# A change to a kernel

A Trainium2 kernel in raw Bass. Each change is traced through the code before it is run; then its result is given, and at the end why.

## The inputs

From the reference program:

~~~python
D_MODEL = 1024
BATCH = 1
SEQ = 2048
DEPTH = 1
CHUNK = 64
Q_BLOCK = 128
MLA_HEADS = 8
MLA_NOPE = 64
MLA_ROPE = 32
MLA_V = 64
MLA_Q_RANK = 256
MLA_KV_RANK = 128
ROPE_THETA = 10000.0
D_MLA = MLA_HEADS * MLA_V
HG_HEADS = 4
HG_DK = 128
HG_DV = 128
D_HG = HG_HEADS * HG_DV
D_MIX = D_MLA + D_HG
IN_SIZES = (MLA_Q_RANK, MLA_KV_RANK, MLA_ROPE, HG_HEADS * HG_DK, HG_HEADS * HG_DV, HG_HEADS * HG_DK, HG_HEADS * HG_DV)
IN_COLS = sum(IN_SIZES)
N_GROUPS = 4
EXPERTS_PER_GROUP = 8
N_EXPERTS = N_GROUPS * EXPERTS_PER_GROUP
TOP_K = 2
D_EXPERT = 512
MOE_BLOCK = 128
RMS_EPS = 1e-6
LN_EPS = 1e-5
ALPHA = (2.0 * DEPTH) ** 0.25
BETA = (8.0 * DEPTH) ** -0.25
kernel_name = "hybrid_mla_hgrn2_hiermoe_deepnorm"
~~~

The reference program's inputs, by name, type and shape:

~~~text
x: float32 [1, 2048, 1024]
positions: int32 [1, 2048]
w_in: float32 [1, 1024, 2464]
q_norm_g: float32 [1, 256]
w_uq: float32 [1, 256, 768]
kv_norm_g: float32 [1, 128]
w_ukv: float32 [1, 128, 1024]
mla_out_g: float32 [1, 512]
hg_lb_logits: float32 [2, 512]
hg_norm_g: float32 [1, 128]
w_out: float32 [1, 1024, 1024]
ln1_g: float32 [1, 1024]
ln1_b: float32 [1, 1024]
w_router_group: float32 [1, 1024, 4]
b_router_group: float32 [1, 4]
w_router_expert: float32 [1, 1024, 32]
b_router_expert: float32 [1, 32]
w1: float32 [1, 32, 1024, 512]
w3: float32 [1, 32, 1024, 512]
w2: float32 [1, 32, 512, 1024]
ln2_g: float32 [1, 1024]
ln2_b: float32 [1, 1024]
~~~

## The kernel

This version passes the check below. Parts that the changes do not touch are left out, as marked.

~~~python
from contextlib import ExitStack
import numpy as np
import concourse.bass as bass
from concourse import mybir
F32 = mybir.dt.float32
I32 = mybir.dt.int32
U32 = mybir.dt.uint32
F32R = mybir.dt.float32r
ALU = mybir.AluOpType
ACT = mybir.ActivationFunctionType
AX = mybir.AxisListType.X
P = 128
SEQ, DM = 2048, 1024
KT = DM // P
Q_RANK, KV_RANK, ROPE = 256, 128, 32
NOPE, VD, HEADS = 64, 64, 8
# ... lines 17 to 31 left out
C = 32
# ... lines 33 to 46 left out
        self.op, self.cell, self.sem = op, cell, sem
# ... lines 48 to 57 left out
def shape_constants():
    c = {}
    c["ident"] = np.eye(P, dtype=np.float32)
    s = np.arange(P)
    c["causal"] = ((s[:, None] <= s[None, :]) & (s[:, None] // C == s[None, :] // C)).astype(np.float32)
    c["before"] = (s[:, None] < s[None, :]).astype(np.float32)
    col = np.zeros((P, 8), np.float32)
    freq = (np.float32(10000.0) ** (-(np.arange(0, ROPE, 2, dtype=np.float32) / np.float32(ROPE)))).astype(np.float32)
    j = s % 64
    col[:, C_INVF] = freq[j % 16]
    col[:, C_TURN] = np.where(j < 32, 0.25, 0.0)
    col[:, C_RAD] = np.where(j < 32, np.pi / 2, 0.0)
    col[:, C_SIGN] = np.where((j >= 32) & (j < 48), -1.0, 1.0)
    col[:, C_REPS] = RMS_EPS
    col[:, C_LEPS] = LN_EPS
    col[:, C_PAD] = SEQ + 1 + s
# ... lines 74 to 82 stand in the diff
    row[:, R_GROUP:R_GROUP + NE] = np.arange(NE) // EPG
    row[:, R_BLOCK:R_BLOCK + P] = np.arange(P)
    c["rows"] = row
    c["token"] = (np.arange(NT)[None, :] * P + s[:, None]).astype(np.float32)
    c["restart"] = np.tile((np.arange(HG * SPAN) % C != 0).astype(np.float32), (P, 1))
    return c
def lay_out(inputs):
    a = {n: np.asarray(v) for n, v in inputs.items()}
    cols = np.concatenate([np.arange(416), np.arange(400, 416), np.arange(384, 400), np.arange(416, 2464)])
    column = lambda v: np.ascontiguousarray(v.reshape(-1, P).T)
    a["w_in"] = np.ascontiguousarray(a["w_in"][0][:, cols])
    for n in ("q_norm_g", "kv_norm_g", "hg_norm_g"):
        a[n] = column(a[n][0])
    a["mla_out_g"] = column(a["mla_out_g"][0])
# ... lines 97 to 103 stand in the diff
    a["hg_lb_logits"] = np.ascontiguousarray(a["hg_lb_logits"].reshape(2, HG, P).transpose(2, 0, 1))
    return a
def phase_0(nc, t, d):
    with ExitStack() as ctx:
        sb = lambda name, shape, dt=F32: ctx.enter_context(nc.sbuf_tensor(name, shape, dt))
        sem = lambda name: ctx.enter_context(nc.semaphore(name))
        pos_i = sb("pos_i", [P, SEQ], I32)
        ang = sb("ang", [P, SEQ])
        turns = sb("turns", [P, SEQ])
# ... lines 113 to 116 left out
        loaded = sem("const_loaded")
        steps = sem("dve0_steps")
        act_steps = sem("act0_steps")
        with nc.Block() as block:
            @block.sync
# ... lines 122 to 128 stand in the diff
                ):
                    sp.dma_start(dst, src).then_inc(loaded, 16)
                sp.dma_start(t["xt"][:], d["x"][0].rearrange("(s i p) n -> s p i n", p=P, i=2)[0]).then_inc(t["x_loaded"], 16)
# ... lines 132 to 138 stand in the diff
                nc.scalar.activation(lbe[:], lbl[:], ACT.Exp).then_inc(act_steps, 1)
                act.wait_ge(steps, 15)
                nc.scalar.activation(t["trig"][:], ang[:], ACT.Sin).then_inc(act_steps, 1)
            @block.vector
            def _(v):
                n = [0]
                def step(ins, after=True):
# ... lines 146 to 152 stand in the diff
                step(v.tensor_tensor(lbm[:], lbl[:, 0, :], lbl[:, 1, :], ALU.max))
                step(v.tensor_tensor(lbl[:, 0, :], lbl[:, 0, :], lbm[:], ALU.subtract))
                step(v.tensor_tensor(lbl[:, 1, :], lbl[:, 1, :], lbm[:], ALU.subtract))
                col = lambda c: t["cols"][:, c:c + 1]
                step(v.tensor_scalar(ang[:], ang[:], col(C_INVF), None, ALU.mult))
                step(v.tensor_scalar(turns[:], ang[:], 1.0 / (2 * np.pi), col(C_TURN), ALU.mult, ALU.add))
# ... lines 159 to 171 left out
                step(v.tensor_scalar(t["trig"][:], t["trig"][:], col(C_SIGN), None, ALU.mult))
def phase_a(nc, t, d):
    with ExitStack() as ctx:
        sb = lambda name, shape, dt=F32: ctx.enter_context(nc.sbuf_tensor(name, shape, dt))
        sems = []
        def sem(name):
            sems.append(nc.alloc_semaphore(name))
            return sems[-1]
        psum = lambda name: ctx.enter_context(nc.psum_tensor(name, [P, 512], F32))
# ... lines 181 to 213 left out
        k_turned = sem("k_turned"); kt_ready = sem("kt_ready"); a_done = sem("a_done"); a_ready = sem("a_ready")
# ... lines 215 to 219 left out
        with nc.Block() as block:
            @block.sync
            def _(sp):
                def span(m, last):
                    if not last:
                        sp.wait_ge(x_turned, m * 4 + 4)
                        sp.dma_start(xt[:], xd[m + 1]).then_inc(x_loaded, 16)
                    sp.wait_ge(r_steps, m * 3 + 3)
                    sp.dma_start(rT[:, :, bass.ds(m * SPAN, SPAN)], ot[:]).then_inc(stored, 16)
                span(0, False)
                with sp.Fori(1, NS - 1) as m:
                    span(m, False)
                span(NS - 1, True)
                sp.wait_ge(stored, 16 * NS)
            @block.tensor
            def _(pe):
# ... lines 236 to 264 left out
                def span(m, last):
# ... lines 266 to 331 left out
                    if not last:
                        pe.wait_ge(a_ready, m * 2 + 2)
# ... lines 334 to 336 left out
                    def update(c):
# ... lines 338 to 340 left out
                        for h in range(HG):
                            ins = pe.matmul(UB[c % 2][:, h * P:(h + 1) * P], kt[j * C:(j + 1) * C, i, h, :],
                                            vt[j * C:(j + 1) * C, i, h * P:(h + 1) * P], start=True, stop=True,
                                            tile_position=(j * C, 0))
# ... lines 345 to 355 left out
                    for c in range(NC):
                        i, j = divmod(c, P // C)
                        if j == 0:
                            pe.wait_ge(a_ready, m * 2 + 1 + i)
# ... lines 360 to 378 left out
            def _(act):
                def xT_part(m):
                    for n in range(0, 4, 2):
                        act.wait_ge(x_turned, m * 4 + 1 + n)
                        nc.scalar.copy(xT[:, 2 * n:2 * n + 2, :], B[(2 + n) % 4][:].rearrange("p (k n) -> p k n", k=2)).then_inc(xT_act, 1)
                xT_part(0)
                def span(m, last):
# ... lines 386 to 415 left out
                    for n, (p, b) in enumerate(((15, 2), (17, 0), (18, 1))):
                        act.wait_ge(projected, m * 18 + p)
                        nc.scalar.copy(cqr[:, n, :], B[b][:, 0:SPAN]).then_inc(c_raw, 1)
# ... lines 419 to 427 left out
                    for i in range(2):
                        act.wait_ge(k_turned, m * 2 + 1 + i)
                        nc.scalar.copy(kt[:, i], B[i][:].rearrange("p (h n) -> p h n", h=HG)).then_inc(kt_ready, 1)
                    since(act, stored, m * 16)
                    act.wait_ge(scaled, m * 3 + 3)
                    for i in range(2):
                        act.wait_ge(inter_done, m * NC + (i + 1) * NC // 2)
                        o = OB[i][:].rearrange("p (h n) -> p h n", h=HG)
                        nc.scalar.copy(ot[:, :, i * P:(i + 1) * P], o).then_inc(o_ready, 1)
# ... lines 437 to 446 left out
            def _(pool):
                nc.gpsimd.memset(state[:, 1], 0.0).then_inc(init, 1)
                nc.gpsimd.memset(lmx[:, :, NC:NC + 1], 0.0).then_inc(init, 1)
            @block.vector
            def _(v):
# ... lines 452 to 457 left out
                def span(m, last):
# ... lines 459 to 497 left out
                    v.tensor_tensor(t["krp"][0:64, bass.ds(m * SPAN, SPAN)], B[3][0:64, 0:SPAN],
                                    t["trig"][0:64, bass.ds(m * SPAN, SPAN)], ALU.mult).then_inc(kr_ready, 1)
# ... lines 500 to 502 left out
                    for i in range(2):
                        v.wait_ge(a_done, m * 2 + 1 + i)
                        v.scalar_tensor_tensor(am[:, i], B[2 + i][:].rearrange("p (h n) -> p h n", h=HG), 3.0e38,
                                               t["causal"][:].unsqueeze(1).broadcast_to([P, HG, P]),
                                               ALU.min, ALU.mult).then_inc(a_ready, 1)
# ... lines 508 to 522 left out
                    v.scalar_tensor_tensor(t["ckvn"][:, bass.ds(m * SPAN, SPAN)], cqr[:, 0, :], t["gkv"][:, 0:1],
# ... lines 524 to 539 left out
HEAD_STEPS = [list(range(NQ)) if h % 2 == 0 else list(range(NQ))[::-1] for h in range(HEADS)]
STEPS_B = [(h, q) for h in range(HEADS) for q in HEAD_STEPS[h]]
NI = len(STEPS_B)
PIECES = [[(2 * q + i) // 4 + 1 for i in range(2)] for _, q in STEPS_B]
EXP_AT = [[sum(map(sum, PIECES[:n])) + i * PIECES[n][0] for i in range(2)] for n in range(NI)]
UNIT_AT = [sum(q + 1 for _, q in STEPS_B[:n]) for n in range(NI + 1)]
UNITS = [(n, g) for n in range(NI) for g in range(STEPS_B[n][1] + 1)]
NU = len(UNITS)
LAG, RING, FOLD_LAG = 4, 6, 2
FOLD_SLOT = {UNIT_AT[n + 1] - 1 + LAG + FOLD_LAG: n for n in range(NI)}
# ... lines 550 to 560 stand in the diff
    if q > 3 or h + 1 == HEADS:
        return []
    pieces = prep_of(h + 1)
# ... lines 564 to 567 left out
def slots_in(n, i):
    if n == 0:
        return range(0)
    if n > NI:
        return range(NU, SLOTS) if i == 0 else range(0)
# ... lines 573 to 575 left out
def bank_order():
    order = [("prep", p) for p in prep_of(0)]
    for n in range(NI):
        for i in range(2):
            order += [("score", (n, i, j)) for j in range(PIECES[n][i])] + [("prep", p) for p in prep_in(n, i)]
# ... lines 581 to 588 stand in the diff
        sb = lambda name, shape, dt=F32: ctx.enter_context(nc.sbuf_tensor(name, shape, dt))
# ... lines 590 to 599 stand in the diff
        oT = sb("oT", [P, 2, 2 * P])
        a = sb("a_out", [P, 4, 2, VD])
        mx = sb("mx", [P, 4, 4])
        mxa = sb("mxa", [P, 2 * NI])
        nmx = sb("nmx", [P, 2 * NI])
        rsum = sb("rsum", [P, 2 * NI, 4])
# ... lines 606 to 613 stand in the diff
        o_copied = sem("o_copied"); o_folded = sem("o_folded"); cleared = sem("cleared"); rs_ready = sem("rs_ready"); rin_ready = sem("rin_ready")
        a_ready = sem("out_ready"); a_stored = [sem(f"out_stored{i}") for i in range(4)]
        wq_d = d["w_uq"].rearrange("g (k p) x c -> g p k x c", p=P)
        wkv_d = d["w_ukv"]
# ... lines 618 to 620 left out
        def width(n, i, j):
            return min(512, (2 * STEPS_B[n][1] + i + 1) * P - j * 512)
        def pair_halves(n, g):
            return ((0, 0), (0, 1), (1, 1)) if g == STEPS_B[n][1] else ((0, 0), (0, 1), (1, 0), (1, 1))
        with nc.Block() as block:
            @block.sync
            def _(sp):
                def weights(g):
                    if g > 1:
# ... lines 630 to 636 stand in the diff
                for name, src in (("ga", d["mla_out_g"]), ("wr", d["w_router"].rearrange("(k p) n -> p k n", p=P)),
                                  ("rb", d["b_router"].broadcast_to([P, NG + NE]))):
                    sp.dma_start(t[name][:], src).then_inc(t["c_loaded"], 16)
                for n, (h, q) in enumerate(STEPS_B):
                    if n % (2 * NQ) == NQ - 1 and 1 < h // 2 + 1 < HEADS // 2:
                        weights(h // 2 + 1)
                    sp.wait_ge(a_ready, n + 1)
                    sp.dma_start(ad[q, :, :, h * VD:(h + 1) * VD], a[:, n % 4]).then_inc(a_stored[n % 4], 16)
                for i in range(4):
                    sp.wait_ge(a_stored[i], 16 * NI // 4)
# ... lines 647 to 654 stand in the diff
                        pe.wait_ge(rope_copied, 2 * e + 2)
                        return S[e]
                    kind, who = S_ORDER[e - 4]
                    if kind == "score":
                        n, i, j = who
                        pe.wait_ge(exp_done, EXP_AT[n][i] + j + 1)
                    elif who[0] == "q":
# ... lines 662 to 668 stand in the diff
                def project(p):
                    kind, h, c = p
                    x, g = h % 2, h // 2 % 2
                    at = slice(c * 512, (c + 1) * 512)
                    if c == 0 and x == 0 and kind == "k":
# ... lines 674 to 680 stand in the diff
                    else:
                        for i in range(4):
                            ins = pe.matmul(b[:, i * P:(i + 1) * P], t["ckvn"][:, (4 * c + i) * P:(4 * c + i + 1) * P],
                                            wv[:, g], start=True, stop=True)
                    ins.then_inc(prep, 1)
                def score(n, i):
# ... lines 687 to 711 stand in the diff
                    ins.then_inc(turned, 1)
# ... lines 713 to 722 stand in the diff
                        pe.wait_ge(v_lo, V_AT[at + 1])
                    pe.wait_ge(t_hi, u + 1)
                    pe.wait_ge(t_lo, u + 1)
                    for m, (kk, w) in enumerate(((0, ph), (1, ph), (1, pl), (0, pl))):
                        narrow = kk == 1 and g == q
                        o = out[:, P:2 * P] if narrow else out
                        at = slice(2 * P, 3 * P) if narrow else slice(kk * 2 * P, (kk + 1) * 2 * P)
                        ins = pe.matmul(o, v[:, 2 * g + kk], w[:, u % RING, at], start=(g == 0 and m == 0), stop=(g == q and m == 3))
# ... lines 731 to 739 stand in the diff
                for n in range(NI + 2):
                    for i in range(2):
# ... lines 742 to 745 left out
                        for s in slots_in(n, i):
                            if s < NU:
                                turn(s)
                            if LAG <= s < NU + LAG:
                                weigh(s - LAG)
                            if s in FOLD_SLOT:
                                fold(FOLD_SLOT[s])
            @block.scalar
            def _(act):
# ... lines 755 to 770 stand in the diff
                                           b[:].rearrange("p (i x c) -> p x i c", i=4, x=2)[:, x]).then_inc(v_hi, 1)
                def exp(n, i, j):
# ... lines 773 to 779 left out
                    nc.scalar.activation(probs(n, i)[:, j * 512:j * 512 + w], S[S_AT["score", (n, i, j)] % 4][:, 0:w], ACT.Exp, scale=SCALE,
                                         bias=nmx[:, tile:tile + 1], accum_out=rsum[:, tile, j:j + 1]).then_inc(exp_done, 1)
                def cast(u):
                    act.wait_ge(turned, u + 1)
# ... lines 784 to 795 stand in the diff
                    for i in range(2):
                        slots = slots_in(n, i)
                        pieces = PIECES[n][i] if n < NI else 0
                        for k in range(max(len(slots), pieces)):
                            if k < len(slots):
                                if slots[k] < NU:
                                    cast(slots[k])
                                if slots[k] in COPY_SLOT:
                                    copy_o(COPY_SLOT[slots[k]])
                            if k < pieces:
                                exp(n, i, k)
# ... lines 807 to 812 stand in the diff
                def rope(p):
# ... lines 814 to 820 stand in the diff
                    v.wait_ge(v_hi, V_AT[PREP_NO[p] + 1])
                    for x in range(2):
                        rows = vs[:, (h + x) % 3, 4 * c:4 * c + 4]
                        v.tensor_tensor(rows[:, :, VD:2 * VD], b[:].rearrange("p (i x c) -> p x i c", i=4, x=2)[:, x],
                                        rows[:, :, 0:VD].bitcast(F32), ALU.subtract).then_inc(v_lo, 1)
# ... lines 826 to 830 left out
                def peak(n, i):
                    tile, pieces, part = 2 * n + i, PIECES[n][i], EXP_AT[n][i]
                    for j in range(pieces):
                        b, w = S[S_AT["score", (n, i, j)] % 4], width(n, i, j)
                        v.wait_ge(scored, part + j + 1)
# ... lines 836 to 841 left out
                    v.wait_ge(mx_all, tile + 1)
                    v.tensor_scalar(nmx[:, tile:tile + 1], mxa[:, tile:tile + 1], -SCALE, None, ALU.mult).then_inc(nmx_ready, 1)
# ... lines 844 to 863 stand in the diff
                for n in range(NI + 2):
                    for i in range(2):
                        if n < NI:
                            peak(n, i)
                            for p in prep_in(n, i):
                                ready(p)
# ... lines 870 to 875 stand in the diff
    with ExitStack() as ctx:
        sb = lambda name, shape, dt=F32: ctx.enter_context(nc.sbuf_tensor(name, shape, dt))
        sem = lambda name: ctx.enter_context(nc.semaphore(name))
        psum = lambda name, n=512: ctx.enter_context(nc.psum_tensor(name, [P, n], F32))
# ... lines 880 to 897 left out
        A = [psum(f"cA{i}") for i in range(1)]
        M = [psum(f"cM{i}") for i in range(4)]
        H = [psum(f"cH{i}") for i in range(2)]
# ... lines 901 to 913 left out
        w_loaded = [sem(f"wo_loaded{i}") for i in range(4)]
# ... lines 915 to 921 left out
        with nc.Block() as block:
            @block.sync
            def _(sp):
                sp.dma_start(rts[:], rT[:, :, 0:2 * P]).then_inc(r_loaded, 16)
                sp.dma_start(ap[:], ad[0]).then_inc(a_loaded, 16)
                w = d["w_out"][0].rearrange("(k p) n -> p k n", p=P)
                for n, k in enumerate(W_ORDER):
                    if n >= 4:
                        sp.wait_ge(wl_ready, n - 3)
                    sp.dma_start(words(n), w[:, k]).then_inc(w_loaded[n % 4], 16)
                sp.dma_start(xs[:], xd[0]).then_inc(x_loaded, 16)
                sp.dma_start(g1[:], d["ln1_g"].broadcast_to([P, DM])).then_inc(g_loaded, 16)
                sp.dma_start(b1[:], d["ln1_b"].broadcast_to([P, DM])).then_inc(g_loaded, 16)
                def step(m, last):
                    if not last:
                        sp.wait_ge(a_norm, m * 2 + 2)
                        sp.dma_start(ap[:], ad[m + 1]).then_inc(a_loaded, 16)
                    for i in range(2):
                        if i == 1 and not last:
                            sp.wait_ge(rl_ready, m * 2 + 2)
                            sp.dma_start(rts[:], rT[:, :, bass.ds((m + 1) * 2 * P, 2 * P)]).then_inc(r_loaded, 16)
                            sp.wait_ge(res, m * 4 + 4)
                            sp.dma_start(xs[:], xd[m + 1]).then_inc(x_loaded, 16)
                        sp.wait_ge(h_ready, m * 2 + 1 + i)
                        sp.dma_start(hd[m, i], hp[:, i]).then_inc(stored[i], 16)
                with sp.Fori(0, STEPS - 1) as m:
                    step(m, False)
                step(STEPS - 1, True)
                for i in range(2):
                    sp.wait_ge(stored[i], 16 * STEPS)
            @block.tensor
            def _(pe):
                def project(m, i):
                    if i > 0 or not isinstance(m, int) or m > 0:
                        pe.wait_ge(res, m * 4 + 2 * i - 2)
                    for part in (1, 0):
# ... lines 958 to 962 left out
                        for half in range(2):
                            at = slice(half * 512, (half + 1) * 512)
# ... lines 965 to 1013 left out
            def _(act):
                act.wait_ge(c_loaded, 3 * 16)
                def split_r(m, i):
# ... lines 1017 to 1019 left out
                    nc.scalar.copy(rh[:, i], rts[:, :, i * P:(i + 1) * P]).then_inc(rh_ready, 1)
                def turned(n, i):
                    act.wait_ge(h_turned, 2 * n + 2)
                    act.wait_ge(l_done, n)
                    nc.scalar.copy(hT[:, i, 4:8, :], H[1][:].rearrange("p (k n) -> p k n", k=4)).then_inc(hT_act, 1)
# ... lines 1025 to 1040 left out
                def step(m, first, last):
                    for i in range(2):
# ... lines 1043 to 1045 left out
                        nc.scalar.copy(ah[:, i], A[0][:].rearrange("p (k n) -> p k n", k=4)).then_inc(ah_ready, 1)
# ... lines 1047 to 1061 left out
                for n, k in enumerate(W_ORDER):
                    act.wait_ge(w_loaded[n % 4], n // 4 * 16 + 16)
                    if k < 4:
                        nc.scalar.activation(wh[:, k], words(n), ACT.Copy, scale=ga[:, k:k + 1]).then_inc(wh_ready, 1)
                    else:
                        nc.scalar.copy(wh[:, k], words(n)).then_inc(wh_ready, 1)
# ... lines 1068 to 1070 left out
            def _(pool):
                pool.wait_ge(g_loaded, 32)
                with pool.Fori(0, STEPS) as m:
                    for i in range(2):
                        pool.wait_ge(h_steps, m * 4 + 2 * i + 2)
                        nc.gpsimd.tensor_tensor(hp[:, i], hp[:, i], b1[:], ALU.add).then_inc(h_ready, 1)
            @block.vector
            def _(v):
# ... lines 1079 to 1094 left out
                def invert(m):
                    v.wait_ge(a_root, m + 1)
                    v.reciprocal(ars[:], ars[:]).then_inc(a_rs, 1)
                def step(m, first, last):
# ... lines 1099 to 1102 left out
                    for i in range(2):
# ... lines 1104 to 1108 left out
                        for half in range(2):
                            sl = slice(half * 512, (half + 1) * 512)
                            v.scalar_tensor_tensor(hp[:, i, sl], xs[:, i, sl], ALPHA, M[2 * i + half][:], ALU.mult, ALU.add).then_inc(res, 1)
                        for half in range(2):
                            v.wait_ge(res, m * 4 + 2 * i + half + 1)
                            v.bn_stats(st[:, i, half, :], hp[:, i, half * 512:(half + 1) * 512]).then_inc(stats, 1)
# ... lines 1115 to 1148 left out
def phase_d(nc, t, d):
    with ExitStack() as ctx:
        sb = lambda name, shape, dt=F32: ctx.enter_context(nc.sbuf_tensor(name, shape, dt))
        sem = lambda name: ctx.enter_context(nc.semaphore(name))
        rows = sb("d_rows", [P, 2 * NE + P])
        before = sb("d_before", [P, P])
# ... lines 1155 to 1171 left out
        loaded = sem("d_loaded"); copied = sem("residual_copied"); steps = sem("dve_d_steps"); exps = sem("d_exps"); ranks = sem("d_ranks")
        at = {}
        with nc.Block() as block:
            @block.vector
            def _(v):
# ... lines 1177 to 1186 left out
                v.wait_ge(loaded, 64)
# ... lines 1188 to 1206 left out
                step(v.tensor_tensor(both[:], oh[:, 0], oh[:, 1], ALU.add), "both")
# ... lines 1208 to 1268 left out
            def _(act):
                act.wait_ge(steps, at["gexp"])
                nc.scalar.activation(gexp[:], gexp[:], ACT.Exp).then_inc(exps, 1)
                act.wait_ge(steps, at["de"])
                nc.scalar.activation(ee[:], de[:], ACT.Exp).then_inc(exps, 1)
            @block.tensor
            def _(pe):
                pe.wait_ge(steps, at["both"])
                b = both[:].rearrange("p n e -> p (n e)")
                pe.matmul(wt[:], before[:], b, start=True, stop=True).then_inc(ranks, 1)
                pe.matmul(al[:], t["ones"][:], b, start=True, stop=True).then_inc(ranks, 1)
                pe.wait_ge(steps, at["at_blk"])
                for n in range(2 * NT):
                    ins = pe.matmul(tk[:, 0:2 * NBP], at_row[:, n], at_blk[:, n].rearrange("p f b -> p (f b)"), start=(n == 0), stop=(n == 2 * NT - 1))
                ins.then_inc(ranks, 1)
            @block.sync
            def _(sp):
                for dst, src in ((rows, "rows"), (before, "before"), (restart, "restart_tiles"), (token, "token")):
                    sp.dma_start(dst[:], d[src]).then_inc(loaded, 16)
                for n in range(4):
                    at_rows = slice(n * SEQ // 4, (n + 1) * SEQ // 4)
                    sp.dma_start(d["z"][at_rows], d["h"][at_rows]).then_inc(copied, 16)
                sp.dma_start(d["z"][SEQ:SEQ + P], d["h"][0:P]).then_inc(copied, 16)
                sp.wait_ge(copied, 16 * 5)
def phase_e(nc, t, d):
    with ExitStack() as ctx:
        sb = lambda name, shape, dt=F32: ctx.enter_context(nc.sbuf_tensor(name, shape, dt))
        sem = lambda name: ctx.enter_context(nc.semaphore(name))
        psum = lambda name, n=512: ctx.enter_context(nc.psum_tensor(name, [P, n], F32))
        class Weights:
            def __init__(self, name, k, n):
# ... lines 1300 to 1303 left out
                self.loaded = sem(name + "_loaded")
# ... lines 1305 to 1347 left out
        with nc.Block() as block:
            @block.sync
            def _(sp):
                def load(w, b, o, before):
                    e = cell(sp, "bexp", b)
                    def fetch(side):
                        if before is not None:
                            sp.wait_ge(w.hi_ready, before)
                        sp.dma_start(w.raw[:, side * w.k:(side + 1) * w.k].bitcast(F32),
                                     w.src[bass.ds(e, 1)].rearrange("o p k n -> p (o k) n")).then_inc(w.loaded, 16)
                    by_side(sp, o, fetch)
                def other(b, o, before, *ws):
                    where_new(sp, o, before, lambda o, before: [load(w, b, o, before) for w in ws])
                def stage(b):
                    if isinstance(b, int) and b == 0:
                        for w in (w1, w3, w2):
                            load(w, 0, 1, None)
                        return
                    order = Order(sp, b)
                    other(b, order.here, order.before, w1, w3)
                    if not isinstance(b, int):
                        other(b - 1, order.before, order.before2, w2)
                for name, src in (("g2", "ln2_g"), ("b2", "ln2_b")):
                    sp.dma_start(t[name][:], d[src].broadcast_to([P, DM])).then_inc(t["ln2_loaded"], 16)
                last = blocks(sp, stage)
                order = Order(sp, last)
                other(last, order.here, order.before, w2)
            @block.gpsimd
            def _(pool):
                hold = Hold("add", t["cell"], held)
                def gather(b, before):
# ... lines 1379 to 1384 left out
                    def fetch(side):
                        nc.gpsimd.indirect_dma_start(out=xg[:, side], out_offset=None, in_=d["h"],
                                                     in_offset=bass.IndirectOffsetOnAxis(ap=idx[:, side:side + 1], axis=0)).then_inc(gathered, 16)
# ... lines 1388 to 1409 left out
            def _(pe):
# ... lines 1411 to 1437 left out
                def second(b, o):
# ... lines 1439 to 1445 left out
                    for half in range(2):
                        at = slice(half * 512, (half + 1) * 512)
# ... lines 1448 to 1452 left out
                    for half in range(2):
                        at = slice(half * 512, (half + 1) * 512)
# ... lines 1455 to 1472 left out
            def split_hi(act, w, b, o=1, before=0):
                def split(o, before):
                    act.wait_ge(w.loaded, o * 16)
                    if not isinstance(b, int) or b > 0:
                        act.wait_ge(w.used, b)
                    nc.scalar.copy(w.hi[:], w.words(o).bitcast(F32)).then_inc(w.hi_ready, 1)
# ... lines 1479 to 1491 left out
            def _(act):
                def x_part(b):
                    for n in range(2):
# ... lines 1495 to 1497 left out
                        nc.scalar.copy(xh[:, 4 * n:4 * n + 4, :], four(X[n][:])).then_inc(xh_ready, 1)
# ... lines 1499 to 1504 left out
                def stage(b):
# ... lines 1506 to 1521 left out
                    nc.scalar.copy(uh[:], four(U[:])).then_inc(uh_ready, 1)
# ... lines 1523 to 1530 left out
            def _(v):
# ... lines 1532 to 1579 left out
def phase_f(nc, t, d):
    with ExitStack() as ctx:
        sb = lambda name, shape, dt=F32: ctx.enter_context(nc.sbuf_tensor(name, shape, dt))
        sem = lambda name: ctx.enter_context(nc.semaphore(name))
        g2, b2, loaded = t["g2"], t["b2"], t["ln2_loaded"]
# ... lines 1585 to 1591 left out
        with nc.Block() as block:
            @block.sync
            def _(sp):
                for i in range(NT):
                    sp.dma_start(z[:, i], zd[i]).then_inc(z_loaded[i], 16)
                for i in range(NT):
                    sp.wait_ge(done, i + 1)
                    sp.dma_start(od[i], z[:, i]).then_inc(stored, 16)
                sp.wait_ge(stored, 16 * NT)
            @block.gpsimd
            def _(pool):
                pool.wait_ge(loaded, 32)
                for i in range(NT):
                    pool.wait_ge(scaled, i + 1)
                    nc.gpsimd.tensor_tensor(z[:, i], z[:, i], b2[:], ALU.add).then_inc(done, 1)
            @block.scalar
            def _(act):
                def take_root(i):
                    act.wait_ge(aggr, i + 1)
                    nc.scalar.activation(sd[:, i:i + 1], mv[:, i, 1:2], ACT.Sqrt, bias=t["cols"][:, C_ZEPS:C_ZEPS + 1]).then_inc(root, 1)
                def norm(i):
                    act.wait_ge(factored, i * 2 + 2)
                    nc.scalar.activation(z[:, i], z[:, i], ACT.Identity, scale=rstd[:, i:i + 1], bias=nmr[:, i:i + 1]).then_inc(normed, 1)
                for i in range(NT):
                    take_root(i)
                    if i >= 1:
                        norm(i - 1)
                norm(NT - 1)
            @block.vector
            def _(v):
                hold = Hold("memset", t["cell"], held_v)
                def measure(i):
                    v.wait_ge(z_loaded[i], 16)
                    for half in range(2):
                        v.bn_stats(st[:, i, half], z[:, i, half * 512:(half + 1) * 512]).then_inc(stats, 1)
                    v.wait_ge(stats, i * 2 + 2)
                    hold(v, i)
                    v.bn_aggr(mv[:, i], st[:, i]).then_inc(aggr, 1)
                def factors(i):
                    v.wait_ge(root, i + 1)
                    v.reciprocal(rstd[:, i:i + 1], sd[:, i:i + 1]).then_inc(factored, 1)
                    v.wait_ge(factored, i * 2 + 1)
                    v.scalar_tensor_tensor(nmr[:, i:i + 1], mv[:, i, 0:1], -1.0, rstd[:, i:i + 1], ALU.mult, ALU.mult).then_inc(factored, 1)
                def gain(i):
                    v.wait_ge(normed, i + 1)
                    v.tensor_tensor(z[:, i], z[:, i], g2[:], ALU.mult).then_inc(scaled, 1)
                v.wait_ge(loaded, 32)
                for i in range(NT):
                    measure(i)
                    if i >= 1:
                        factors(i - 1)
                    if i >= 2:
                        gain(i - 2)
                factors(NT - 1)
                gain(NT - 2)
                gain(NT - 1)
def build(nc, d):
    with ExitStack() as ctx:
        t = {}
        def keep(ctx, name, shape, dt=F32):
# ... lines 1652 to 1657 stand in the diff
        t["w_in_loaded"] = [ctx.enter_context(nc.semaphore(f"w_in_loaded{i}")) for i in range(len(W_PARTS))]
        t["x_loaded"] = ctx.enter_context(nc.semaphore("x_loaded"))
        with ExitStack() as attn:
            keep(attn, "trig", [P, SEQ])
            keep(attn, "cqn", [P, 2, SEQ])
            keep(attn, "ckvn", [P, SEQ])
            keep(attn, "krp", [P, SEQ])
            for name, n in (("gq", 2), ("gkv", 1)):
                keep(attn, name, [P, n])
            with ExitStack() as proj:
                keep(proj, "wi", [P, KT, W_COLS])
                keep(proj, "restart", [P, HG * SPAN])
                keep(proj, "xt", [P, 2, DM])
                for name, n in (("ghg", 1), ("lb", HG), ("oml", HG), ("noml", HG)):
                    keep(proj, name, [P, n])
                phase_0(nc, t, d)
                phase_a(nc, t, d)
            for name, shape in (("wr", [P, KT, NG + NE]), ("rb", [P, NG + NE]), ("ga", [P, 4])):
                keep(attn, name, shape)
# ... lines 1677 to 1680 left out
def route_and_experts(nc, t, d):
    with ExitStack() as ctx:
# ... lines 1683 to 1688 left out
        t["ln2_loaded"] = ctx.enter_context(nc.semaphore("ln2_loaded"))
# ... lines 1690 to 1710 left out
~~~

## The check

Each version is built for the chip and then run in the instruction-level simulator with its race detector on. The run must end, and the outputs must be finite and agree with the reference within bounds. A version can fail by a data race, a semaphore race, a deadlock, NaN or inf, wrong values, a read of memory that it has not written, or a refusal by the build. The simulator fills memory that was never written with NaN and refuses most reads of bytes that still belong to an earlier tile. The race detector takes semaphore waits and drains, with what follows from them, as order. Queue order serves between TensorE's matmuls and transposes, except in the row-tile case below; on another engine it does not order a compute instruction's write after an earlier compute instruction's read, whatever the distance. It also counts as data races, when nothing orders them, two engines on one PSUM bank and 32-partition quadrant, reads included; two matmuls from different row tiles of one tiling mode into one bank and quadrant; and two Pool instructions in which different Q7 cores both read or both write the same 16 partitions, the cores being counted from each operand's start partition. A wait on an engine's compute instruction covers its earlier compute instructions. Most reads of SBUF or PSUM bytes last written under another tensor's name are refused, padding included.

## Change 1, to the kernel above

~~~diff
--- before.py
+++ after.py
@@ -74,9 +74,9 @@
     col[:, C_ZEPS] = LN_EPS / (ALPHA * ALPHA)
     c["cols"] = col
     fold = np.zeros((P, P), np.float32)
-    fold[:64, 64:] = (s[:64, None] % 32 == s[None, :64] % 32)
-    fold[:, :64] = (s[:, None] % 64 == s[None, :64])
+    fold[:64] = (s[:64, None] % 32 == s[None, :] % 32)
     c["fold"] = fold
+    c["stack"] = (s[:, None] % VD == s[None, :VD]).astype(np.float32)
     c["restart_tiles"] = np.tile((np.arange(NT * NE) % NT != 0).astype(np.float32), (P, 1))
     row = np.zeros((P, 2 * NE + P), np.float32)
     row[:, R_EXPERT:R_EXPERT + NE] = np.arange(NE)
@@ -97,7 +97,8 @@
     a["w_router"] = np.concatenate([a["w_router_group"][0], a["w_router_expert"][0]], axis=1)
     a["b_router"] = np.concatenate([a["b_router_group"], a["b_router_expert"]], axis=1)
     w = a["w_uq"][0].reshape(Q_RANK, HEADS, NOPE + ROPE)
-    w = w[:, :, np.concatenate([np.arange(96), np.arange(80, 96), np.arange(64, 80)])]
+    even = np.concatenate([np.arange(96), np.arange(80, 96), np.arange(64, 80)])
+    w = np.stack([w[:, h, np.roll(even, h % 2 * 64)] for h in range(HEADS)], axis=1)
     a["w_uq"] = np.ascontiguousarray(w.reshape(Q_RANK, HEADS // 2, 2, P).transpose(1, 0, 2, 3))
     w = a["w_ukv"][0].reshape(KV_RANK, HEADS // 2, 2, 2, NOPE)
     a["w_ukv"] = np.ascontiguousarray(w.transpose(1, 3, 0, 2, 4))
@@ -122,7 +123,7 @@
             def _(sp):
                 sp.dma_start(pos_i[:], d["positions"].broadcast_to([P, SEQ])).then_inc(loaded, 16)
                 for dst, src in (
-                    (t["ident"][:], d["ident"]), (t["causal"][:], d["causal"]), (t["fold"][:], d["fold"]),
+                    (t["ident"][:], d["ident"]), (t["causal"][:], d["causal"]), (t["fold"][:], d["fold"]), (t["stack"][:], d["stack"]),
                     (t["cols"][:], d["cols"]), (t["restart"][:], d["restart"]),
                     (lbl[:], d["hg_lb_logits"]), (t["gq"][:], d["q_norm_g"]),
                     (t["gkv"][:], d["kv_norm_g"]), (t["ghg"][:], d["hg_norm_g"]),
@@ -132,7 +133,7 @@
                 w = d["w_in"].rearrange("(k p) n -> p k n", p=P)
                 for (lo, hi), sem_ in zip(W_PARTS, t["w_in_loaded"]):
                     sp.dma_start(t["wi"][:, :, lo:hi], w[:, :, lo:hi]).then_inc(sem_, 16)
-                sp.wait_ge(loaded, 160)
+                sp.wait_ge(loaded, 176)
             @block.scalar
             def _(act):
                 act.wait_ge(steps, 6)
@@ -146,7 +147,7 @@
                     n[0] += 1
                     ins.then_inc(steps, 1)
                     v.wait_ge(steps, n[0])
-                v.wait_ge(loaded, 160)
+                v.wait_ge(loaded, 176)
                 step(v.tensor_copy(ang[:], pos_i[:]))
                 step(v.memset(t["ones"][:], 1.0))
                 step(v.memset(t["cell"][:], 0.0))
@@ -550,11 +551,11 @@
 COPY_SLOT = {UNIT_AT[n + 1] - 1 + LAG: n for n in range(NI)}
 SLOTS = NU + LAG + FOLD_LAG
 def prep_of(h):
-    return [(kind, h, c) for c in range(4) for kind in (("k", "q", "v") if h % 2 == 0 else ("k", "q"))]
+    return [(kind, h, c) for c in range(4) for kind in (("k", "q", "v") if h % 2 == 0 else ("q",))]
 PREP = [p for h in range(HEADS) for p in prep_of(h)]
 PREP_NO = {p: n for n, p in enumerate(PREP)}
 V_AT = [sum(2 * (p[0] == "v") for p in PREP[:n]) for n in range(len(PREP) + 1)]
-K_AT = [sum(p[0] == "k" for p in PREP[:n]) for n in range(len(PREP) + 1)]
+K_AT = [sum(2 * (p[0] == "k") for p in PREP[:n]) for n in range(len(PREP) + 1)]
 Q_AT = [sum(p[0] == "q" for p in PREP[:n]) for n in range(len(PREP) + 1)]
 def prep_in(n, i):
     h, q = STEPS_B[n]
@@ -581,8 +582,6 @@
     return order
 S_ORDER = bank_order()
 S_AT = {e: n for n, e in enumerate(S_ORDER)}
-T_ORDER = [e for s in range(SLOTS + 1) for e in ([("unit", s)] if s < NU else []) + ([("fold", FOLD_SLOT[s])] if s in FOLD_SLOT else [])]
-T_AT = {e: n for n, e in enumerate(T_ORDER)}
 NTB = 2
 def phase_b(nc, t, d):
     with ExitStack() as ctx:
@@ -590,10 +589,10 @@
         sem = lambda name: ctx.enter_context(nc.semaphore(name))
         psum = lambda name, n=512: ctx.enter_context(nc.psum_tensor(name, [P, n], F32))
         wq = sb("wq", [P, 2, 2, 2, P])
-        wk = sb("wk", [P, 2, 2, NOPE])
+        wk = sb("wk", [P, 2, 2 * NOPE])
         wv = sb("wv", [P, 2, 2 * VD])
         qT = sb("qT", [P, 2, SEQ])
-        kT = sb("kT", [P, 2, SEQ])
+        kT = sb("kT", [P, 4, SEQ])
         vs = sb("v_split", [P, 3, NT, 2 * VD], F32R)
         pr = [t["krp"]] + [sb(f"pr{i}", [P, SEQ]) for i in range(3)]
         ph = sb("prT_hi", [P, RING, 512], F32R); pl = sb("prT_lo", [P, RING, 512], F32R)
@@ -606,8 +605,8 @@
         rin = sb("rin", [P, 2 * NI])
         S = [psum(f"pS{i}") for i in range(4)]
         T = [psum(f"pT{i}") for i in range(NTB)]
-        O = [psum(f"pO{i}")[:, 0:2 * P] for i in range(2)]
-        w_loaded = [sem("w_loaded0"), sem("w_loaded1")]; folded = sem("folded"); rope_copied = sem("rope_copied")
+        O = [psum(f"pO{i}") for i in range(2)]
+        w_loaded = [sem("w_loaded0"), sem("w_loaded1")]; folded = sem("folded"); rope_copied = sem("rope_copied"); rope_again = sem("rope_again")
         prep = sem("prep"); q_copied = sem("q_copied"); q_roped = sem("q_roped"); k_copied = sem("k_copied"); v_hi = sem("v_hi"); v_lo = sem("v_lo")
         scored = sem("s_scored"); masked = sem("masked"); mx_part = sem("mx_part"); mx_all = sem("mx_all"); nmx_ready = sem("nmx_ready")
         exp_done = sem("exp_done"); turned = sem("turned"); t_hi = sem("t_hi"); t_lo = sem("t_lo"); weighed = sem("weighed")
@@ -630,7 +629,7 @@
                         sp.wait_ge(prep, PREP_NO["q", 2 * g - 3, 3] + 1)
                         sp.wait_ge(prep, PREP_NO["v", 2 * g - 4, 3] + 1)
                     sp.dma_start(wq[:, g % 2], wq_d[g]).then_inc(w_loaded[g % 2], 16)
-                    sp.dma_start(wk[:, g % 2], wkv_d[g, 0]).then_inc(w_loaded[g % 2], 16)
+                    sp.dma_start(wk[:, g % 2], wkv_d[g, 0].rearrange("p x c -> p (x c)")).then_inc(w_loaded[g % 2], 16)
                     sp.dma_start(wv[:, g % 2], wkv_d[g, 1].rearrange("p x c -> p (x c)")).then_inc(w_loaded[g % 2], 16)
                 weights(0)
                 weights(1)
@@ -647,8 +646,7 @@
             @block.tensor
             def _(pe):
                 for c in range(4):
-                    ins = pe.matmul(S[c][64:128, :], t["fold"][0:64, 64:128], t["krp"][0:64, c * 512:(c + 1) * 512],
-                                    start=True, stop=True, tile_position=(0, 64))
+                    ins = pe.matmul(S[c][:], t["fold"][0:64, :], t["krp"][0:64, c * 512:(c + 1) * 512], start=True, stop=True)
                     ins.then_inc(folded, 1)
                 def free_bank(e):
                     if e < 4:
@@ -662,7 +660,7 @@
                         pe.wait_ge(q_copied, Q_AT[PREP_NO[who]] + 1)
                         pe.wait_ge(q_roped, Q_AT[PREP_NO[who]] + 1)
                     elif who[0] == "k":
-                        pe.wait_ge(k_copied, K_AT[PREP_NO[who]] + 1)
+                        pe.wait_ge(k_copied, K_AT[PREP_NO[who] + 1])
                     else:
                         pe.wait_ge(v_lo, V_AT[PREP_NO[who] + 1])
                     return S[e % 4]
@@ -674,7 +672,7 @@
                         pe.wait_ge(w_loaded[g], h // 4 * 48 + 48)
                     b = free_bank(S_AT["prep", p])
                     if kind == "k":
-                        ins = pe.matmul(b[0:64, :], wk[:, g, x, :], t["ckvn"][:, at], start=True, stop=True)
+                        ins = pe.matmul(b[:], wk[:, g], t["ckvn"][:, at], start=True, stop=True)
                     elif kind == "q":
                         for k in range(2):
                             ins = pe.matmul(b[:], wq[:, g, k, x, :], t["cqn"][:, k, at], start=(k == 0), stop=(k == 1))
@@ -687,25 +685,21 @@
                     h, q = STEPS_B[n]
                     x, at = h % 2, slice((2 * q + i) * P, (2 * q + i + 1) * P)
                     if i == 0:
-                        pe.wait_ge(k_copied, 4 * h + q // 2 + 1)
+                        if h == 2:
+                            pe.wait_ge(rope_again, 2)
+                        pe.wait_ge(k_copied, K_AT[PREP_NO["k", h - x, q // 2] + 1])
                         pe.wait_ge(q_copied, 4 * h + q // 2 + 1)
                         pe.wait_ge(q_roped, 4 * h + q // 2 + 1)
                     for j in range(PIECES[n][i]):
                         b, w = free_bank(S_AT["score", (n, i, j)]), width(n, i, j)
                         keys = slice(j * 512, j * 512 + w)
-                        pe.matmul(b[:, 0:w], qT[:, x, at], kT[:, x, keys], start=True, stop=True).then_inc(scored, 1)
-                def free_turn(e):
-                    if e >= NTB:
-                        kind, who = T_ORDER[e - NTB]
-                        if kind == "unit":
-                            pe.wait_ge(t_lo, who + 1)
-                        else:
-                            pe.wait_ge(a_ready, who + 1)
-                    return T[e % NTB]
+                        pe.matmul(b[:, 0:w], qT[:, x, at], kT[:, h % 4, keys], start=True, stop=True).then_inc(scored, 1)
                 def turn(u):
                     n, g = UNITS[u]
                     pe.wait_ge(exp_done, EXP_AT[n][1] + g // 2 + 1)
-                    b = free_turn(T_AT["unit", u])
+                    if u >= NTB:
+                        pe.wait_ge(t_lo, u - NTB + 1)
+                    b = T[u % NTB]
                     for m, (kk, i) in enumerate(pair_halves(n, g)):
                         kt = 2 * g + kk
                         ins = pe.transpose(b[:, m * P:(m + 1) * P], probs(n, i)[:, kt * P:(kt + 1) * P], t["ident"][:])
@@ -713,10 +707,10 @@
                 def weigh(u):
                     n, g = UNITS[u]
                     h, q = STEPS_B[n]
-                    out = O[n % 2]
+                    out = O[n % 2][:, 0:2 * P]
                     v = vs[:, h % 3]
                     if g == 0 and n >= 2:
-                        pe.wait_ge(o_copied, n - 1)
+                        pe.wait_ge(a_ready, n - 1)
                     if g % 2 == 0:
                         at = PREP_NO["v", h - h % 2, g // 2]
                         pe.wait_ge(v_hi, V_AT[at + 1])
@@ -731,9 +725,9 @@
                     ins.then_inc(weighed, 1)
                 def fold(n):
                     pe.wait_ge(o_copied, n + 1)
-                    b = free_turn(T_AT["fold", n])
                     for i in range(2):
-                        ins = pe.matmul(b[:, i * VD:(i + 1) * VD], oT[:, n % 2, i * P:(i + 1) * P], t["fold"][:, 0:VD], start=True, stop=True)
+                        ins = pe.matmul(O[n % 2][:, 2 * P + i * VD:2 * P + (i + 1) * VD], oT[:, n % 2, i * P:(i + 1) * P], t["stack"][:],
+                                        start=True, stop=True)
                     ins.then_inc(o_folded, 1)
                 for p in prep_of(0):
                     project(p)
@@ -755,16 +749,20 @@
                 for c in range(4):
                     act.wait_ge(folded, c + 1)
                     for x in range(2):
-                        nc.scalar.copy(kT[64:128, x, c * 512:(c + 1) * 512], S[c][64:128, :]).then_inc(rope_copied, 1)
+                        half = slice(64 - 64 * x, 128 - 64 * x)
+                        nc.scalar.copy(kT[half, x, c * 512:(c + 1) * 512], S[c][half, :]).then_inc(rope_copied, 1)
                 def copy(p):
                     kind, h, c = p
                     m, at = PREP_NO[p], slice(c * 512, (c + 1) * 512)
                     b = S[S_AT["prep", p] % 4]
                     act.wait_ge(prep, m + 1)
                     if kind == "q":
-                        nc.scalar.copy(qT[0:64, h % 2, at], b[0:64, :]).then_inc(q_copied, 1)
+                        half = slice(h % 2 * 64, h % 2 * 64 + 64)
+                        nc.scalar.copy(qT[half, h % 2, at], b[half, :]).then_inc(q_copied, 1)
                     elif kind == "k":
-                        nc.scalar.copy(kT[0:64, h % 2, at], b[0:64, :]).then_inc(k_copied, 1)
+                        for x in range(2):
+                            half = slice(x * 64, x * 64 + 64)
+                            nc.scalar.copy(kT[half, (h + x) % 4, at], b[half, :]).then_inc(k_copied, 1)
                     else:
                         for x in range(2):
                             nc.scalar.copy(vs[:, (h + x) % 3, 4 * c:4 * c + 4, 0:VD],
@@ -784,12 +782,12 @@
                     if u >= RING:
                         act.wait_ge(weighed, u - RING + 1)
                     w = len(pair_halves(*UNITS[u])) * P
-                    nc.scalar.copy(ph[:, u % RING, 0:w], T[T_AT["unit", u] % NTB][:, 0:w]).then_inc(t_hi, 1)
+                    nc.scalar.copy(ph[:, u % RING, 0:w], T[u % NTB][:, 0:w]).then_inc(t_hi, 1)
                 def copy_o(n):
                     act.wait_ge(weighed, UNIT_AT[n + 1])
                     if n >= 2:
                         act.wait_ge(o_folded, n - 1)
-                    nc.scalar.copy(oT[:, n % 2], O[n % 2]).then_inc(o_copied, 1)
+                    nc.scalar.copy(oT[:, n % 2], O[n % 2][:, 0:2 * P]).then_inc(o_copied, 1)
                 for p in prep_of(0):
                     copy(p)
                 for n in range(NI + 2):
@@ -807,6 +805,12 @@
                             if k == 0 and n < NI:
                                 for p in prep_in(n, i):
                                     copy(p)
+            @block.gpsimd
+            def _(pool):
+                pool.wait_ge(rope_copied, 8)
+                for x in range(2):
+                    half = slice(64 - 64 * x, 128 - 64 * x)
+                    nc.gpsimd.tensor_copy(kT[half, 2 + x], kT[half, x]).then_inc(rope_again, 1)
             @block.vector
             def _(v):
                 v.memset(rsum[:], 0.0).then_inc(cleared, 1)
@@ -814,7 +818,8 @@
                     kind, h, c = p
                     m, at = PREP_NO[p], slice(c * 512, (c + 1) * 512)
                     v.wait_ge(prep, m + 1)
-                    v.tensor_tensor(qT[64:128, h % 2, at], S[S_AT["prep", p] % 4][64:128, :], t["trig"][64:128, at], ALU.mult).then_inc(q_roped, 1)
+                    half = slice(64 - h % 2 * 64, 128 - h % 2 * 64)
+                    v.tensor_tensor(qT[half, h % 2, at], S[S_AT["prep", p] % 4][half, :], t["trig"][half, at], ALU.mult).then_inc(q_roped, 1)
                 def split_v(p):
                     kind, h, c = p
                     b = S[S_AT["prep", p] % 4]
@@ -844,20 +849,21 @@
                 def rest(u):
                     w = len(pair_halves(*UNITS[u])) * P
                     v.wait_ge(t_hi, u + 1)
-                    v.tensor_tensor(pl[:, u % RING, 0:w], T[T_AT["unit", u] % NTB][:, 0:w], ph[:, u % RING, 0:w].bitcast(F32),
+                    v.tensor_tensor(pl[:, u % RING, 0:w], T[u % NTB][:, 0:w], ph[:, u % RING, 0:w].bitcast(F32),
                                     ALU.subtract).then_inc(t_lo, 1)
-                def divide(n):
-                    h, q = STEPS_B[n]
+                def invert(n):
                     both = slice(2 * n, 2 * n + 2)
                     v.wait_ge(exp_done, EXP_AT[n][1] + PIECES[n][1])
                     v.tensor_reduce(rin[:, both], rsum[:, both], AX, ALU.add).then_inc(rs_ready, 1)
                     v.wait_ge(rs_ready, n + 1)
                     v.reciprocal(rin[:, both], rin[:, both]).then_inc(rin_ready, 1)
+                def divide(n):
+                    both = slice(2 * n, 2 * n + 2)
                     v.wait_ge(rin_ready, n + 1)
                     v.wait_ge(o_folded, n + 1)
                     if n >= 4:
                         v.wait_ge(a_stored[n % 4], 16 * (n // 4))
-                    v.tensor_tensor(a[:, n % 4], T[T_AT["fold", n] % NTB][:, 0:2 * VD].rearrange("p (i c) -> p i c", i=2),
+                    v.tensor_tensor(a[:, n % 4], O[n % 2][:, 2 * P:2 * P + 2 * VD].rearrange("p (i c) -> p i c", i=2),
                                     rin[:, both].unsqueeze(2).broadcast_to([P, 2, VD]), ALU.mult).then_inc(a_ready, 1)
                 for p in prep_of(0):
                     ready(p)
@@ -870,6 +876,8 @@
                         for s in slots_in(n, i):
                             if s < NU:
                                 rest(s)
+                            if s in COPY_SLOT:
+                                invert(COPY_SLOT[s])
                             if s in FOLD_SLOT:
                                 divide(FOLD_SLOT[s])
 def phase_c(nc, t, d):
@@ -1652,6 +1660,7 @@
             t[name] = ctx.enter_context(nc.sbuf_tensor(name, shape, dt))
         for name in ("ident", "fold", "causal", "ones"):
             keep(ctx, name, [P, P])
+        keep(ctx, "stack", [P, VD])
         keep(ctx, "cols", [P, 8])
         keep(ctx, "cell", [P, 8])
         keep(ctx, "lg", [P, NT, NG + NE])
~~~

### Trace

1. The hunks in order.
- shape_constants: `fold` rows 0-63 now fill all 128 columns and rows 64-127 are zero; new constant `stack`, [128, 64].
- lay_out: `w_uq` columns of odd heads are rolled by 64.
- phase_0: one more load, and `loaded` goes from 160 to 176 in two waits.
- Tables: odd heads lose their "k" prep, `K_AT` counts 2 per k, and `T_ORDER`/`T_AT` go.
- phase_b storage: `wk` is flattened, `kT` goes from 2 to 4 slots, `O` becomes whole banks, and there is a new semaphore `rope_again`.
- sync: the `wk` load is rearranged.
- tensor: rope fold over 128 rows, k waits, k projection of two heads, score reads `kT[:, h % 4]`, `turn` waits on `t_lo`, `weigh` waits on `a_ready`, `fold` writes `O` columns 256-383.
- scalar: half-partition copies. gpsimd: a new block duplicates rope rows. vector: q rope half, `invert` split out of `divide`, `divide` reads `O`.
- build: `stack` is kept.

2. Constants and loads. Does 176 match? The loads are pos_i, ident, causal, fold, stack, cols, restart, lbl, gq, gkv and ghg: eleven, and 11 × 16 = 176. `stack` is loaded under its own name before phase_b reads it. It holds s % 64 == column, which the old `fold[:, 0:64]` held. This closes.

3. Rope layout. Output row p of `t["fold"][0:64, :]` times `krp[0:64]` is krp[p % 32] + krp[32 + p % 32], so all 128 rows carry the rope key. The copies take rows 64-127 into slot 0 and rows 0-63 into slot 1. `np.roll(even, 64)` puts even[64:128] (rope and turned rope) at 0-63 and nope at 64-127, which agrees with q copied from `half = slice(h % 2 * 64, ...)`. `trig` is built from `j = s % 64`, so its rows 0-63 repeat in 64-127, and the odd-head product with `trig[0:64]` is right. The values agree.

4. Is the PSUM sharing of `S[c]` safe? For q, ScalarE reads one 64-partition half and VectorE the other, which are different quadrants. The Trainium skill's PSUM page says different quadrants of one bank may be accessed at the same time. `free_bank` waits for both `q_copied` and `q_roped`. For the first four preps it waits for `rope_copied` at 2e + 2, which covers both copies of S[e]. This closes.

5. The k path. `wk[:, g]` is [128, 128], with head h in columns 0-63 and head h+1 in columns 64-127, so the matmul's output has head h in rows 0-63, head h+1 in rows 64-127. ScalarE copies them to slots h % 4 and (h+1) % 4, at two `k_copied` each. For h = 1, q = 7 the score waits `K_AT[PREP_NO["k", 0, 3] + 1]` = 8, which is all four columns for both heads. Head 4 reuses slots 0 and 1 during head 3; its k copy follows a `prep` increment from a matmul issued after the scores of heads 0 and 1, and the skill has matmuls complete in program order. This closes.

6. The Pool copies. Are they ordered and legal? `pool.wait_ge(rope_copied, 8)` covers all eight rope copies. The operands are SBUF, with start partitions 64 and 0. The two instructions touch disjoint partitions, so no two Q7 cores share a 16-partition block. The nope rows ScalarE writes lie in the other half. `pe.wait_ge(rope_again, 2)` stands before the first score of head 2, so slots 2 and 3 are written before they are read. This closes.

7. Space. kT gains 2 × 2048 × 4 = 16384 bytes. The printed phase_b tiles come to about 136.8 kB, attention tiles to about 42.3 kB and outer printed tiles to about 4.7 kB: roughly 184 kB against some 213 kB usable. A few outer lines are left out, but the margin is about 29 kB. PSUM is 4 + 2 + 2 banks, as before.

8. `fold` and `weigh` share a bank. `fold(n)` uses `start=True`, which clears the bits of the whole bank, so no group may be open there. `weigh` of step n+2 waits `a_ready` for n+1, hence for divide(n), which follows fold(n). Data order is therefore safe. The cost is a new chain: first `weigh` of step n+2, after `divide(n)`, after `fold(n)`. Does TensorE issue `fold(n)` before that `weigh`?

9. Slots. With LAG = 4 and FOLD_LAG = 2, `fold(n)` stands at slot UNIT_AT[n+1] - 1 + 6 = UNIT_AT[n+1] + 5. The first `weigh` of step n+2 stands at UNIT_AT[n+2] + 4, which is UNIT_AT[n+1] + q(n+1) + 1 + 4. With q(n+1) = 7 that is +12, and with q(n+1) = 1 it is +6; both come after the fold. With q(n+1) = 0 it is +5, the same slot.

10. Which is first inside a slot? The loop reads `turn(s)`, then `weigh(s - LAG)`, then `fold(FOLD_SLOT[s])`. So `weigh` precedes `fold`. Does q(n+1) = 0 occur with a step n+2 following? Head 1 runs q = 7 down to 0, so step 15 is (1, 0) and step 16 is (2, 0).

11. Real numbers. UNIT_AT[8] = 36. Steps 8 to 14 add 8+7+6+5+4+3+2 = 35, so UNIT_AT[15] = 71 and UNIT_AT[16] = 72. At slot 76, `weigh(72)` is unit (16, 0): g == 0 and n >= 2, so `pe.wait_ge(a_ready, n - 1)` asks for 15. The 15th `a_ready` increment is divide(14), which has `v.wait_ge(o_folded, n + 1)`, also 15. The 15th `o_folded` increment is fold(14), and `FOLD_SLOT[76]` = 14: it stands right behind the blocked `weigh(72)` on the same engine.

12. Could another path raise `a_ready`? Only `divide` increments it, once per step, and `o_folded` is raised only in `fold`. The old wait was `o_copied >= 15`, from copy_o(14) at slot 71 + 3 = 74, whose weighing had already been issued. That is why the old order ran. The omitted `slots_in` body deals out whole slots and cannot reorder the two calls within slot 76.

13. Remaining places. `turn(u)` waits `t_lo` for u - 1, and `rest` waits `t_hi`, so both readers of T have finished. `invert(n)` runs at COPY_SLOT, before `divide(n)` in VectorE order, and the wait on `rin_ready` orders the read. `copy_o(n)` waits `o_folded` n - 1 for oT reuse. The body of `prep_in` is left out; nothing printed faults it with four pieces.

14. Weighing. Everything up to slot 75 is ordered and holds right values on the printed lines. At slot 76 TensorE waits for VectorE, which waits for a matmul queued behind that wait. This is certain on every schedule, so the run should stop there. The forecast is a deadlock.

Verdict before the run: it deadlocks (chance of passing: 3 in 100).

### Result

The version deadlocked.

~~~text
DeadlockException: Deadlock detected!
simulate(): machine quiescent with 5 timeline(s) still parked — deadlock:
  Core 0: PE waits for DVE, DVE waits for PE.
  The program has branches, so an instruction said to be still to come may never run.
  Core 0: PE is stuck at I-3420 (EventSemaphore, just before kernel.py:724): out_ready (Sem136) is 14 and must be >= 15. DVE I-9642 (TensorTensor, kernel.py:866) would add 1, but comes 1 instruction after I-9641, where DVE is stuck; 49 more instructions would add to it.
  Core 0: DVE is stuck at I-9641 (EventSemaphore, just before kernel.py:866): o_folded (Sem132) is 14 and must be >= 15. PE I-3428 (Matmult, kernel.py:729) would add 1, but comes 7 instructions after I-3420, where PE is stuck; 49 more instructions would add to it.
  Core 0: ACT is stuck at I-7622 (EventSemaphore, just before kernel.py:790): weighed (Sem130) is 72 and must be >= 73. PE I-3425 (Matmult, kernel.py:724) would add 1, but comes 5 instructions after I-3420, where PE is stuck; 215 more instructions would add to it.
  Core 0: SP is stuck at I-1927 (DMACopy, kernel.py:643): out_ready (Sem136) is 14 and must be >= 15. DVE I-9642 (TensorTensor, kernel.py:866) would add 1, but comes 1 instruction after I-9641, where DVE is stuck; 49 more instructions would add to it.
  Core 0: PL is stuck at I-11515 (EventSemaphore, just after kernel.py:813): barrier_Pool_Activation_PE_DVE_SP_gather (Sem96) is 0 and must be >= 4. ACT I-11506 (Drain, just after kernel.py:790) would add 1, but comes 888 instructions after I-7622, where ACT is stuck; 19 more instructions would add to it.
~~~

## Trying a fix

Steps 8 to 11 found it: out_ready 14 of 15 is weigh(72)'s wait, o_folded 14 of 15 is divide(14)'s, and fold(14) is queued behind. ACT's weighed 73 is copy_o(16). fold(15) meets weigh(73) likewise at slot 77. Folding first within a slot keeps the bank guard.

~~~diff
--- before.py
+++ after.py
@@ -741,8 +741,8 @@
                             if s < NU:
                                 turn(s)
+                            if s in FOLD_SLOT:
+                                fold(FOLD_SLOT[s])
                             if LAG <= s < NU + LAG:
                                 weigh(s - LAG)
-                            if s in FOLD_SLOT:
-                                fold(FOLD_SLOT[s])
             @block.scalar
             def _(act):
~~~

At slot 76, fold(14) needs only copy_o(14), placed at slot 74 with all its weighing issued. divide(14) can then release weigh(72); rest(76) needs cast(76), which precedes copy_o(16), so no new cycle appears. Slot 77 and the later head boundaries repeat this. The fold never clears an open group, because its bank's next group starts behind it. No storage changes. The remaining risk is a fault in heads 2 to 7 that the stop hid. Chance of passing: 88 in 100.

The patched version passed the check.

The run confirms that folding first within a slot removes the deadlock; it was not run on a chip. The patch cures the fault and keeps `a_ready` as guard of the shared bank, with nothing of the change taken back. Given up is an overlap: where q(n+1) is above 0, that slot's weighing, in the other bank, now also stands behind the fold's wait for `o_copied`. Only boundaries from an odd head to an even one repeat the shared slots.

## Why change 1 failed

A wait may not stand ahead, in its own engine's queue, of the work that its count needs. `weigh` now waits for `a_ready`, which rests on a fold issued by TensorE itself, so that fold has to be called first even where both fall in one slot.

The earlier kernel was protected because `o_copied` came from ScalarE after weighing already issued, and its fold wrote `T`, not `O`.

A chip would hang too (not run): the Trainium skill's page on hangs names unsatisfiable semaphore waits as a cause, and both waits are in the program.

The trace in hindsight. Steps 9 to 11 decided it, and they hold.

Step 12 assumed whole slots from the partly omitted `slots_in`; the message bears out the order. Step 13 leaves `prep_in` partly unseen and step 7 an incomplete space sum. The patched version, which differs only in the order of the two calls, passed with these in place, along with the Pool copies, the half-partition copies and the shared `O` bank; no run tested any of them alone.

To carry over. When a wait in a software-pipelined loop is moved to a later event that depends on work the waiting engine itself issues, compare the issue slots of both calls for the shortest step, and read which call comes first where the slots are equal.
